# Ordering of the Pool engine's operand splits for the attention groups against the TensorEngine's score matmuls

A Trainium2 kernel in raw Bass, reviewed for correctness before it was run.

## The reference

~~~python
import math
import jax, jax.numpy as jnp
from jax import lax
import numpy as np
D_MODEL = 1024
BATCH = 1
SEQ = 512
DEPTH = 2
GRID_W = 64
CTX_LEN = 256
MLA_HEADS = 8
MLA_NOPE = 64
MLA_ROPE = 32
MLA_QK = MLA_NOPE + MLA_ROPE
MLA_V = 64
MLA_Q_RANK = 768
MLA_KV_RANK = 256
MLA_WIDTH = MLA_HEADS * MLA_V
MLA_SCALE = 1.0 / math.sqrt(MLA_QK)
NA_HEADS = 4
NA_HEAD_DIM = 64
NA_WIDTH = NA_HEADS * NA_HEAD_DIM
NA_WIN_R = 8
NA_WIN_C = 16
NA_SCALE = 1.0 / math.sqrt(NA_HEAD_DIM)
POOL_WINDOWS = (2, 4, 8, 16)
POOL_GROUPS = 4
POOL_GROUP_DIM = 64
POOL_WIDTH = POOL_GROUPS * POOL_GROUP_DIM
MIX_WIDTH = MLA_WIDTH + NA_WIDTH + POOL_WIDTH
IN_COLS = MLA_Q_RANK + MLA_KV_RANK + MLA_ROPE + 3 * NA_WIDTH + POOL_WIDTH
D_FF = 2816
N_MOD = 9
ROPE_BASE = 10000.0
Q_BLOCK = 128
EPS = 1e-6
kernel_name = "hybrid_mla_natten_pool_macaron_dit"
def rms_norm(x, gain=None):
    xf = x.astype(jnp.float32)
    y = xf * lax.rsqrt(jnp.mean(xf * xf, axis=-1, keepdims=True) + EPS)
    if gain is not None:
        y = y * gain.astype(jnp.float32)
    return y.astype(x.dtype)
def modulate(h, shift, scale):
    return h * (1.0 + scale) + shift
def swiglu(h, w_gate, w_up, w_down):
    return (jax.nn.silu(h @ w_gate) * (h @ w_up)) @ w_down
def split_cols(z):
    sizes = (MLA_Q_RANK, MLA_KV_RANK, MLA_ROPE, NA_WIDTH, NA_WIDTH, NA_WIDTH, POOL_WIDTH)
    idx, acc = [], 0
    for s in sizes[:-1]:
        acc += s
        idx.append(acc)
    return jnp.split(z, idx, axis=-1)
def axial_rope_tables(n_tok):
    t = jnp.arange(n_tok, dtype=jnp.int32)
    row = (t // GRID_W).astype(jnp.float32)
    col = (t % GRID_W).astype(jnp.float32)
    axis_dim = MLA_ROPE // 2
    inv_freq = ROPE_BASE ** (-jnp.arange(0, axis_dim, 2, dtype=jnp.float32) / axis_dim)
    ar = row[:, None, None] * inv_freq
    ac = col[:, None, None] * inv_freq
    return (jnp.cos(ar), jnp.sin(ar), jnp.cos(ac), jnp.sin(ac))
def rotate(x, cos, sin):
    h = x.shape[-1] // 2
    x1, x2 = x[..., :h], x[..., h:]
    cos = cos.astype(x.dtype)
    sin = sin.astype(x.dtype)
    return jnp.concatenate([x1 * cos - x2 * sin, x1 * sin + x2 * cos], axis=-1)
def axial_rope(x, cos_r, sin_r, cos_c, sin_c):
    a = MLA_ROPE // 2
    return jnp.concatenate([rotate(x[..., :a], cos_r, sin_r), rotate(x[..., a:], cos_c, sin_c)], axis=-1)
def attend(q, k, v, scale):
    s = jnp.einsum('bqhd,bkhd->bhqk', q, k).astype(jnp.float32) * scale
    p = jax.nn.softmax(s, axis=-1).astype(v.dtype)
    return jnp.einsum('bhqk,bkhd->bqhd', p, v)
def blocked_attention(q, k, v, scale):
    B, N, H, Dk = q.shape
    nb = N // Q_BLOCK
    qb = q.reshape(B, nb, Q_BLOCK, H, Dk).transpose(1, 0, 2, 3, 4)
    out = lax.map(lambda qi: attend(qi, k, v, scale), qb)
    return out.transpose(1, 0, 2, 3, 4).reshape(B, N, H, v.shape[-1])
def mla_qkv(cq_in, ckv_in, kr_in, g_cq, w_q_up, g_ckv, w_kv_up, g_q, g_k, rope):
    B, N, _ = cq_in.shape
    q = (rms_norm(cq_in, g_cq) @ w_q_up).reshape(B, N, MLA_HEADS, MLA_QK)
    kv = (rms_norm(ckv_in, g_ckv) @ w_kv_up).reshape(B, N, MLA_HEADS, MLA_NOPE + MLA_V)
    k_nope, v = kv[..., :MLA_NOPE], kv[..., MLA_NOPE:]
    k_rope = jnp.broadcast_to(kr_in[:, :, None, :], (B, N, MLA_HEADS, MLA_ROPE))
    k = jnp.concatenate([k_nope, k_rope], axis=-1)
    q = rms_norm(q, g_q)
    k = rms_norm(k, g_k)
    if rope is not None:
        q = jnp.concatenate([q[..., :MLA_NOPE], axial_rope(q[..., MLA_NOPE:], *rope)], axis=-1)
        k = jnp.concatenate([k[..., :MLA_NOPE], axial_rope(k[..., MLA_NOPE:], *rope)], axis=-1)
    return q, k, v
def na_qkv(q_in, k_in, v_in, g_q, g_k):
    B, N, _ = q_in.shape
    shp = (B, N, NA_HEADS, NA_HEAD_DIM)
    return (rms_norm(q_in.reshape(shp), g_q), rms_norm(k_in.reshape(shp), g_k), v_in.reshape(shp))
def neighborhood_attention(q, k, v, k_ctx, v_ctx, rpb, rows):
    B, S, H, D = q.shape
    kr = min(NA_WIN_R, rows)
    kc = NA_WIN_C
    qg = q.reshape(B, rows, GRID_W, H, D)
    kg = k.reshape(B, rows, GRID_W, H, D)
    vg = v.reshape(B, rows, GRID_W, H, D)
    col = jnp.arange(GRID_W)
    col_start = jnp.clip(col - kc // 2, 0, GRID_W - kc)
    col_idx = col_start[:, None] + jnp.arange(kc)
    col_off = col_idx - col[:, None] + (NA_WIN_C - 1)
    def one_row(r):
        r0 = jnp.clip(r - kr // 2, 0, rows - kr)
        kblk = lax.dynamic_slice_in_dim(kg, r0, kr, axis=1)
        vblk = lax.dynamic_slice_in_dim(vg, r0, kr, axis=1)
        kn = kblk[:, :, col_idx]
        vn = vblk[:, :, col_idx]
        qr = lax.dynamic_index_in_dim(qg, r, axis=1, keepdims=False)
        row_off = r0 + jnp.arange(kr) - r + (NA_WIN_R - 1)
        bias = rpb[:, row_off[None, :, None], col_off[:, None, :]]
        s_loc = jnp.einsum('bwhd,brwkhd->bhwrk', qr, kn).astype(jnp.float32) * NA_SCALE
        s_loc = (s_loc + bias.astype(jnp.float32)).reshape(B, H, GRID_W, kr * kc)
        s_ctx = jnp.einsum('bwhd,bchd->bhwc', qr, k_ctx).astype(jnp.float32) * NA_SCALE
        p = jax.nn.softmax(jnp.concatenate([s_loc, s_ctx], axis=-1), axis=-1).astype(v.dtype)
        p_loc = p[..., :kr * kc].reshape(B, H, GRID_W, kr, kc)
        p_ctx = p[..., kr * kc:]
        return (jnp.einsum('bhwrk,brwkhd->bwhd', p_loc, vn)
                + jnp.einsum('bhwc,bchd->bwhd', p_ctx, v_ctx))
    out = lax.map(one_row, jnp.arange(rows))
    return out.transpose(1, 0, 2, 3, 4).reshape(B, S, H, D)
def multiscale_pool(u, w_pool, pool_scale):
    B, N, _ = u.shape
    uf = u.astype(jnp.float32)
    cs = jnp.concatenate([jnp.zeros((B, 1, POOL_WIDTH), jnp.float32), jnp.cumsum(uf, axis=1)], axis=1)
    t = jnp.arange(N)
    outs = []
    for g, w in enumerate(POOL_WINDOWS):
        lo = jnp.clip(t - w // 2, 0, N)
        hi = jnp.clip(t + w // 2, 0, N)
        seg = cs[:, :, g * POOL_GROUP_DIM:(g + 1) * POOL_GROUP_DIM]
        cnt = (hi - lo).astype(jnp.float32)[None, :, None]
        outs.append((seg[:, hi] - seg[:, lo]) / cnt - uf[..., g * POOL_GROUP_DIM:(g + 1) * POOL_GROUP_DIM])
    pooled = jnp.stack(outs, axis=2).astype(u.dtype)
    y = jnp.einsum('bngc,gcd->bngd', pooled, w_pool)
    return y.reshape(B, N, POOL_WIDTH) * pool_scale
def token_mixing(hx, hc, w_in, g_cq, w_q_up, g_ckv, w_kv_up, g_mla_q, g_mla_k,
                 g_na_q, g_na_k, na_rpb, w_pool, pool_scale, w_out, rope, rows, need_ctx):
    B, S, _ = hx.shape
    C = hc.shape[1]
    zx = split_cols(hx @ w_in)
    zc = split_cols(hc @ w_in)
    qa_x, ka_x, va_x = mla_qkv(zx[0], zx[1], zx[2], g_cq, w_q_up, g_ckv, w_kv_up, g_mla_q, g_mla_k, rope)
    qa_c, ka_c, va_c = mla_qkv(zc[0], zc[1], zc[2], g_cq, w_q_up, g_ckv, w_kv_up, g_mla_q, g_mla_k, None)
    ya_x = blocked_attention(qa_x, jnp.concatenate([ka_c, ka_x], axis=1),
                             jnp.concatenate([va_c, va_x], axis=1), MLA_SCALE).reshape(B, S, MLA_WIDTH)
    qb_x, kb_x, vb_x = na_qkv(zx[3], zx[4], zx[5], g_na_q, g_na_k)
    qb_c, kb_c, vb_c = na_qkv(zc[3], zc[4], zc[5], g_na_q, g_na_k)
    yb_x = neighborhood_attention(qb_x, kb_x, vb_x, kb_c, vb_c, na_rpb, rows).reshape(B, S, NA_WIDTH)
    yc_x = multiscale_pool(zx[6], w_pool, pool_scale)
    out_x = jnp.concatenate([ya_x, yb_x, yc_x], axis=-1) @ w_out
    if not need_ctx:
        return out_x, None
    ya_c = attend(qa_c, ka_c, va_c, MLA_SCALE).reshape(B, C, MLA_WIDTH)
    yb_c = attend(qb_c, kb_c, vb_c, NA_SCALE).reshape(B, C, NA_WIDTH)
    yc_c = multiscale_pool(zc[6], w_pool, pool_scale)
    out_c = jnp.concatenate([ya_c, yb_c, yc_c], axis=-1) @ w_out
    return out_x, out_c
def setup_inputs(seed: int = 0) -> dict:
    key = jax.random.key(seed)
    ks = jax.random.split(key, 24)
    f32 = jnp.float32
    L = DEPTH
    def nrm(k, shape, s):
        return jax.random.normal(k, shape, f32) * s
    return {
        "x": nrm(ks[0], (BATCH, SEQ, D_MODEL), 1.0),
        "c": nrm(ks[1], (BATCH, D_MODEL), 1.0),
        "ctx": nrm(ks[2], (BATCH, CTX_LEN, D_MODEL), 1.0),
        "c_ctx": nrm(ks[3], (D_MODEL,), 1.0),
        "w_mod": nrm(ks[4], (L, D_MODEL, N_MOD * D_MODEL), 0.5 * D_MODEL ** -0.5),
        "b_mod": nrm(ks[5], (L, N_MOD * D_MODEL), 0.02),
        "w_ffn_gate": nrm(ks[6], (L, 2, D_MODEL, D_FF), D_MODEL ** -0.5),
        "w_ffn_up": nrm(ks[7], (L, 2, D_MODEL, D_FF), D_MODEL ** -0.5),
        "w_ffn_down": nrm(ks[8], (L, 2, D_FF, D_MODEL), D_FF ** -0.5),
        "w_in": nrm(ks[9], (L, D_MODEL, IN_COLS), D_MODEL ** -0.5),
        "g_cq": 1.0 + nrm(ks[10], (L, MLA_Q_RANK), 0.05),
        "w_q_up": nrm(ks[11], (L, MLA_Q_RANK, MLA_HEADS * MLA_QK), MLA_Q_RANK ** -0.5),
        "g_ckv": 1.0 + nrm(ks[12], (L, MLA_KV_RANK), 0.05),
        "w_kv_up": nrm(ks[13], (L, MLA_KV_RANK, MLA_HEADS * (MLA_NOPE + MLA_V)), MLA_KV_RANK ** -0.5),
        "g_mla_q": 1.0 + nrm(ks[14], (L, MLA_QK), 0.05),
        "g_mla_k": 1.0 + nrm(ks[15], (L, MLA_QK), 0.05),
        "g_na_q": 1.0 + nrm(ks[16], (L, NA_HEAD_DIM), 0.05),
        "g_na_k": 1.0 + nrm(ks[17], (L, NA_HEAD_DIM), 0.05),
        "na_rpb": nrm(ks[18], (L, NA_HEADS, 2 * NA_WIN_R - 1, 2 * NA_WIN_C - 1), 0.1),
        "w_pool": nrm(ks[19], (L, POOL_GROUPS, POOL_GROUP_DIM, POOL_GROUP_DIM), POOL_GROUP_DIM ** -0.5),
        "pool_scale": 1.0 + nrm(ks[20], (L, POOL_WIDTH), 0.05),
        "w_out": nrm(ks[21], (L, MIX_WIDTH, D_MODEL), MIX_WIDTH ** -0.5),
    }
def reference(x, c, ctx, c_ctx, w_mod, b_mod, w_ffn_gate, w_ffn_up, w_ffn_down, w_in,
              g_cq, w_q_up, g_ckv, w_kv_up, g_mla_q, g_mla_k, g_na_q, g_na_k, na_rpb,
              w_pool, pool_scale, w_out):
    B, S, D = x.shape
    rows = S // GRID_W
    rope = axial_rope_tables(S)
    xc = ctx
    for l in range(DEPTH):
        last = l == DEPTH - 1
        mx = (jax.nn.silu(c) @ w_mod[l] + b_mod[l]).reshape(B, N_MOD, 1, D)
        mc = (jax.nn.silu(c_ctx) @ w_mod[l] + b_mod[l]).reshape(1, N_MOD, 1, D)
        x = x + 0.5 * mx[:, 2] * swiglu(modulate(rms_norm(x), mx[:, 0], mx[:, 1]),
                                        w_ffn_gate[l, 0], w_ffn_up[l, 0], w_ffn_down[l, 0])
        xc = xc + 0.5 * mc[:, 2] * swiglu(modulate(rms_norm(xc), mc[:, 0], mc[:, 1]),
                                          w_ffn_gate[l, 0], w_ffn_up[l, 0], w_ffn_down[l, 0])
        yx, yc = token_mixing(modulate(rms_norm(x), mx[:, 3], mx[:, 4]),
                              modulate(rms_norm(xc), mc[:, 3], mc[:, 4]),
                              w_in[l], g_cq[l], w_q_up[l], g_ckv[l], w_kv_up[l], g_mla_q[l], g_mla_k[l],
                              g_na_q[l], g_na_k[l], na_rpb[l], w_pool[l], pool_scale[l], w_out[l],
                              rope, rows, not last)
        x = x + mx[:, 5] * yx
        x = x + 0.5 * mx[:, 8] * swiglu(modulate(rms_norm(x), mx[:, 6], mx[:, 7]),
                                        w_ffn_gate[l, 1], w_ffn_up[l, 1], w_ffn_down[l, 1])
        if not last:
            xc = xc + mc[:, 5] * yc
            xc = xc + 0.5 * mc[:, 8] * swiglu(modulate(rms_norm(xc), mc[:, 6], mc[:, 7]),
                                              w_ffn_gate[l, 1], w_ffn_up[l, 1], w_ffn_down[l, 1])
    return x
_drawn_inputs = setup_inputs
def setup_inputs(seed=0):
    import zlib
    import numpy as np
    out = dict(_drawn_inputs(seed))
    spreads = {}
    factors = {'ctx': 3.042,
     'g_cq': 8.0,
     'g_ckv': 8.0,
     'g_mla_q': 8.0,
     'g_mla_k': 8.0,
     'g_na_q': 8.0,
     'g_na_k': 8.0,
     'na_rpb': 25.055,
     'pool_scale': 5.949}
    for name, (base, spread) in spreads.items():
        noise = np.random.default_rng([zlib.crc32(name.encode()), seed]).standard_normal(out[name].shape)
        drawn = base * np.exp(spread * noise) if base else spread * noise
        out[name] = __import__('jax').numpy.asarray(drawn.astype(out[name].dtype))
    for name, factor in factors.items():
        out[name] = (out[name] * factor).astype(out[name].dtype)
    return out
~~~

## The kernel before

This version failed with a data race:

~~~text
RaceCondition: Single-core race (core 0)
WRITE(qs_hi1_104) without proper synchronization with prior op READ(ck_hi_82) which is PE instruction #4691, but this WRITE is only synchronized with PE instructions through #4686.
Prior Instruction I-4497 :  PE Matmult out=[dt.float32@pair0_set+512:[[1024, 128], [1, 512]]] in=[dt.float32r@reg_lo_55_set+512:[[4608, 128], [1, 512]], dt.float32r@ck_hi_82_set+512:[[1536, 128], [1, 128]]] start_tensor_calc=False stop_tensor_calc=False tile_size=(128, 128) tile_position=(0, 0) 
Current Instruction I-1322 :  PL TensorCopy out=[dt.float32r@qs_hi1_104_set:[[768, 96], [1, 768]]] in=[dt.float32@q_f_75_set+768:[[6144, 96], [1, 768]]]  update:S[a_hi]++1
~~~

Parts that the change does not touch are left out, as marked.

~~~python
from contextlib import ExitStack
import numpy as np
import concourse.bass as bass
from concourse import mybir
F32 = mybir.dt.float32
F32R = mybir.dt.float32r
ALU = mybir.AluOpType
ACT = mybir.ActivationFunctionType
AX_X = mybir.AxisListType.X
P = 128
D_MODEL = 1024
KD = D_MODEL // P
SEQ, CTX = 512, 256
TOK = SEQ + CTX
PARTS = ((0, SEQ), (SEQ, TOK))
DEPTH = 2
GRID_W = 64
MLA_HEADS, NOPE, ROPE, V_DIM = 8, 64, 32, 64
QK = NOPE + ROPE
Q_RANK, KV_RANK = 768, 256
MLA_SCALE = QK ** -0.5
NA_HEADS, NA_DIM, WIN_R, WIN_C = 4, 64, 8, 16
NA_WIDTH = NA_HEADS * NA_DIM
NA_SCALE = NA_DIM ** -0.5
POOL_G = 4
D_FF = 2816
HALF = D_FF // P // 2
N_MOD = 9
MOD_TILES = N_MOD * KD
EPS = 1e-6
NEG = -1.0e30
C_Q, C_KV, C_KR = 0, Q_RANK, Q_RANK + KV_RANK
C_QN = C_KR + ROPE
C_KN, C_VN, C_POOL = C_QN + NA_WIDTH, C_QN + 2 * NA_WIDTH, C_QN + 3 * NA_WIDTH
RPB_R, RPB_C = 2 * WIN_R - 1, 2 * WIN_C - 1
BIAS_SLOTS = RPB_R - 1
STATS = 6
V_BMOD, V_GCQ, V_GCKV, V_PSC, V_GQ, V_GK, V_GNQ, V_GNK, V_C = 0, 72, 78, 80, 82, 83, 84, 85, 86
PAD = 8
POOLW = PAD + CTX + PAD + SEQ + PAD
MIX_ORDER = [("pool", 0), ("cq", 0), ("cq", 1), ("cq", 2), ("wpool", 0), ("pool", 1), ("cq", 3), ("cq", 4), ("cq", 5),
             ("wpool", 1), ("ckv", 0), ("ckv", 1)]
MIX_COL = {"pool": C_POOL, "cq": C_Q, "ckv": C_KV}
# ... lines 44 to 51 left out
MIX_FEATURES = _n
# ... lines 53 to 59 left out
UNITS = [units_of(l) for l in range(DEPTH)]
KQ, KKV = Q_RANK // P, KV_RANK // P
HALF_Q = MLA_HEADS // 2 * QK
KV_COLS = MLA_HEADS * (NOPE + V_DIM)
VN_PITCH = NA_WIDTH + ROPE
WREG = 2 * 2304
PIECES = [("qn", KD, 2560, NA_WIDTH, c * P, P) for c in range(2)] + [("kn", KD, 0, NA_WIDTH, c * P, P) for c in range(2)] + \
# ... lines 67 to 69 left out
T_P = len(MIX_ORDER)
T_WO = T_P + len(PIECES)
PIECE_OF = {"qn": (0, 2, 2560, NA_WIDTH, NA_WIDTH, KD), "kn": (2, 4, 0, NA_WIDTH, NA_WIDTH, KD),
            "vn": (4, 7, 2304, VN_PITCH, VN_PITCH, KD), "q0": (7, 9, 0, HALF_Q, HALF_Q, KQ),
            "q1": (9, 11, 2304, HALF_Q, HALF_Q, KQ), "kv": (11, 13, 0, KV_COLS, KV_COLS, KKV)}
SPLIT_AT = {("qn", 0, 0): 2, ("qn", 0, 1): 3, ("kn", 0, 0): 4, ("kn", 0, 1): 5, ("kn", 0, 2): 6, ("vn", 0, 0): 7,
            ("vn", 0, 1): 8, ("q", 0, 0): 9, ("q", 0, 1): 10, ("q", 1, 0): 11, ("q", 1, 1): 12}
REGION_AFTER = {2: ("ckv", 1), 4: "qn", 7: "kn", 9: "vn", 11: "q0"}
FF_TILES = 2 * (2 * HALF + KD)
WIDTHS = []
FF_T0, FF_O0, MIX_T0, MIX_O0 = [], [], [], []
N_START = SEQ // P + CTX // P + 2
# ... lines 82 to 94 left out
N_TILES, O_END = len(WIDTHS), _o
# ... lines 96 to 123 left out
START_MOD = 2 * KD
MOD_GROUP = 4
FF_SEGS = [
# ... lines 127 to 131 left out
def last_pair(inst, half):
    return max((v0 + b - 1 for _, b, _, v0 in FF_SEGS[inst][half] if v0 is not None), default=None)
FF_EXTRA = [[19, 31], [None] * 2, [None] * 2, [None] * 2]
def program(nc, x, c, ctx_in, c_ctx, w_mod, b_mod, w_gate, w_up, w_down, w_in, g_cq, w_q_up, g_ckv, w_kv_up,
            g_mla_q, g_mla_k, g_na_q, g_na_k, na_rpb, w_pool, pool_scale, w_out,
            k_ident, k_cos, k_sin, k_invcnt, out, na_bias):
    with ExitStack() as ctx:
        def sem(name):
            return ctx.enter_context(nc.semaphore(name))
# ... lines 141 to 185 left out
        RQ, RK = Q_RANK // P, KV_RANK // P
# ... lines 187 to 240 left out
        pair = [ctx.enter_context(nc.psum_tensor(f"pair{i}", [P, 1024], F32)) for i in range(2)]
        pmid = ctx.enter_context(nc.psum_tensor("pmid", [P, 1024], F32))
        psum2 = ctx.enter_context(nc.psum_tensor("psum2", [P, 1024], F32))
# ... lines 244 to 274 left out
        a_hi, a_lo, v_hi_done = sem("a_hi"), sem("a_lo"), sem("v_hi_done")
        a_s, a_max, a_exp, a_rsum, a_copied, a_t, a_pth, a_ptl, a_pv, a_out = (
            sem(f"a_{k}") for k in ("s", "max", "exp", "rsum", "copied", "t", "pth", "ptl", "pv", "out"))
        a_added = sem("a_added")
        bias_hi_done, bias_lo_done, ident_ready = sem("bias_hi_done"), sem("bias_lo_done"), sem("ident_ready")
# ... lines 280 to 382 left out
        def norm_scale(eng, q, k):
            n, (b0, _) = norms[q], norm_bases(q)
            if k == 0:
                eng.wait_ge(n_bc, q + 1)
                eng.wait_ge(n_acc, n["adds"])
            if b0 + max(0, k - 1):
                eng.wait_ge(n_lo, b0 + max(0, k - 1))
            for p, (a, b) in enumerate(PARTS):
                if a >= n["w"]:
# ... lines 392 to 431 left out
        X_NORM = {}
# ... lines 433 to 475 left out
        MOD_ORDER = [1, 3, 0, 2]
# ... lines 477 to 511 left out
        NEXT_BLOCK = {0: (0, 1), 1: (1, 0), 2: (1, 1)}
# ... lines 513 to 686 left out
        def last_unit(l, key):
            return max(u for u, unit in enumerate(UNITS[l]) if unit_key(unit) == key)
        def first_unit(l, kind):
            return min(u for u, unit in enumerate(UNITS[l]) if unit[0] == kind)
        TURNS = {"qn": 1, "kn": 1, "vn": 0, "q": 1, "kv": 2}
        NORMED, TURN_AT, EV_DVE, EV_ACT, Q_UNITS, TURN_EV = [[], []], [[], []], [0], [0], [0], [[], []]
# ... lines 693 to 710 left out
        BANKS = [pmid[:, 0:512], pmid[:, 512:1024], psum2[:, 0:512], psum2[:, 512:1024]]
        C_READS = 5
        def turn_bank(l, u, b=0):
            return BANKS[(TURN_AT[l][u] - TURN_AT[l][0] + b) % 4]
        def mod_pairs_before(l):
            lasts = [last_pair(i, half) for i in range(2 * l + 1) for half in range(2)] + \
                [v for i in range(2 * l + 1) for v in FF_EXTRA[i]]
            return max(v for v in lasts if v is not None) + 1 - PAIR_0
        def unit_product(eng, l, u):
            kind, g, t = UNITS[l][u]
# ... lines 721 to 839 left out
        def mix_sp(eng, l):
# ... lines 841 to 852 left out
            for i in range(2):
                for j in range(2):
                    if i:
                        eng.wait_ge(a_s, ATT_C0[l] + 4 * nb + (nb // 2) * j + SEQ // P)
                    eng.dma_start(na_tt[:, j, :], na_bias[l, 2 * i + j]).then_inc(tt_loaded[j], 16)
            eng.wait_ge(a_s, ATT_C0[l] + group_first(l, MLA_HEADS + 1))
            for j in range(2):
                wo_load(eng, l, Nth(j, 1, MIX_T0[l] + T_WO), wo_first)
            eng.wait_ge(a_out, (ATT_C0[l] + 6 * nb) // 2)
            for i in steps(eng, 1, KD // 2):
                for j in range(2):
# ... lines 864 to 1142 left out
        PARTS_TURNED = [0, 5 + 3 * 2 * (SEQ // P)]
# ... lines 1144 to 1212 left out
                src, cur, lo, hi = pu, 0, begin, POOLW
                for reach in ((1, 1) if c == 0 else (1, 1, 2, 4)):
                    back, ahead = (1, 0) if src is pu else (reach, reach)
                    lo, hi = lo + back, hi - ahead
                    eng.tensor_tensor(ps[cur][:, lo:hi], src[:, lo - back:hi - back], src[:, lo + ahead:hi + ahead],
                                      ALU.add).then_inc(pool_step, 1)
                    done += 1
                    eng.wait_ge(pool_step, done)
                    src, cur = ps[cur], 1 - cur
                eng.wait_ge(inv_loaded, 16 * (2 * l + c + 1))
                a, b = begin + PAD, POOLW - PAD
                for g in range(2):
                    r = slice(g * 64, g * 64 + 64)
                    eng.tensor_tensor(ps[0][r, a:b], ps[g][r, a:b], inv_cnt[r, a:b], ALU.mult).then_inc(pool_step, 1)
                    done += 1
                eng.wait_ge(pool_step, done)
                eng.tensor_tensor(ps[0][:, a:b], ps[0][:, a:b], pu[:, a:b], ALU.subtract).then_inc(pool_step, 1)
                done += 1
            turn_tables(eng, l)
            turn_keys(eng, l)
            turn_queries(eng, l)
            attention_pool(eng, l)
        def att_chunks(l):
            return 12 if l < DEPTH - 1 else 8
        ATT_C0 = [0, 6 * 12]
        ATT_SPLITS = 22
        def chunk_info(l, c):
            pair_n, c = divmod(c, att_chunks(l))
            per = att_chunks(l) // 2
            j, q0 = c // per, (c % per) * P
            kind, i = ("mla", pair_n) if pair_n < 4 else ("na", pair_n - 4)
            return kind, i, j, q0, (PARTS if q0 < SEQ else PARTS[1:])
        def n_chunks(l):
            return 6 * att_chunks(l)
        def att_group(l, c):
            kind, i, j, q0, _ = chunk_info(l, c)
            return (2 * i + j, q0 == 0) if kind == "mla" else (MLA_HEADS + i, q0 == 0 and j == 0)
        def group_first(l, g):
            per = att_chunks(l) // 2
            return g * per if g < MLA_HEADS else (MLA_HEADS + 2 * (g - MLA_HEADS)) * per
        GROUPS = MLA_HEADS + 2
        def splits(g, w=TOK):
            qh, ql, kh, kl = att_set[g % 2]
            if g < MLA_HEADS:
                return 2 * g, [(q_f[0:QK, g, 0:w], qh[0:QK, 0:w], ql[0:QK, 0:w]), (k_f[0:QK, g, :], kh[0:QK, :], kl[0:QK, :])]
            i = g - MLA_HEADS
            values = vn_f[:, :, i * P:(i + 1) * P].rearrange("p k (j d) -> p k j d", j=2)
            return 2 * MLA_HEADS + 3 * i, [(na_f[:, i, 0:w], qh[:, 0:w], ql[:, 0:w]), (na_f[:, i + 2, :], kh[:, :], kl[:, :]),
                                           (values, vn_both[i][:, :, :, 0:NA_DIM], vn_both[i][:, :, :, NA_DIM:])]
        def biased(l, c):
            kind, _, _, q0, _ = chunk_info(l, c)
            return kind == "na" and q0 < SEQ
        def bias_tables(l, c):
            kind, i, j, _, _ = chunk_info(l, c)
            return 4 * l + 2 * i + j + 1
        def bias_at(l, s):
            nb = att_chunks(l)
            per = nb // 2
            return {2: (0, 0), 4: (0, 1), 4 * nb + per + 2: (1, 0), 5 * nb + 2: (1, 1)}.get(s)
        def latent_parts(l, c):
            return sum(1 for layer in range(l + 1) for x in range(c if layer == l else n_chunks(layer))
                       if chunk_info(layer, x)[3] < SEQ)
        Y_ORDER = [0, 1, 2, 3, 6, 7, 4, 5]
        def y_split_at(l, s):
            pair_n, at = divmod(s, att_chunks(l))
            return {1: [0], 2: [1], 3: [2], 4: [3, 6, 7], 5: [4]}.get(pair_n, []) if at == 7 else []
        def y_done(l, k):
            return (ATT_C0[l] + (k + 1) * att_chunks(l)) // 2
        def y_src(k, w):
            return y_f[:, k, 0:w] if k < 6 else yp_f[:, k - 6, 0:w]
        def y_hi(eng, l, k):
            w = y_cols(l)[-1][1]
            eng.activation(h_hi[:, k, 0:w], y_src(k, w), ACT.Copy).then_inc(y_hi_done, 1)
        def wait_if(eng, semaphore, value):
            if value > 0:
                eng.wait_ge(semaphore, value)
        def attention_pe(eng, l):
            c0, n = ATT_C0[l], n_chunks(l)
            for u in (len(UNITS[l]) - 2, len(UNITS[l]) - 1):
                eng.wait_ge(acc_free[uo(l, u).odd], read_out(uo(l, u)))
            eng.wait_ge(ev_act, EV_ACT[l + 1])
            eng.wait_ge(ident_ready, 1)
            for s in range(n + 4):
                if s < n:
                    kind, i, j, q0, keys = chunk_info(l, s)
                    g, new = att_group(l, s)
                    qh, ql, kh, kl = att_set[g % 2]
                    rows = slice(0, QK) if kind == "mla" else slice(j * NA_DIM, (j + 1) * NA_DIM)
                    if new:
                        eng.wait_ge(a_lo, ATT_SPLITS * l + splits(g)[0] + len(splits(g)[1]))
                    wait_if(eng, a_exp, c0 + s - 1)
                    if biased(l, s):
                        eng.wait_ge(bias_lo_done, bias_tables(l, s))
                    for a, b in keys:
                        dst, q = pair[s % 2][:, a:b], slice(q0, q0 + P)
                        eng.matmul(dst, qh[rows, q], kh[rows, a:b], start=True, stop=False)
                        eng.matmul(dst, qh[rows, q], kl[rows, a:b], start=False, stop=False)
                        if biased(l, s) and a == 0:
                            first = (BIAS_SLOTS // 2 - 1 - 2 * (q0 // P)) * GRID_W
                            for table in (na_hi, na_lo):
                                eng.matmul(dst, ident_r[:, :], table[:, j, first:first + SEQ], start=False, stop=False)
                        last = eng.matmul(dst, ql[rows, q], kh[rows, a:b], start=False, stop=True)
                    last.then_inc(a_s, 1)
                if 2 <= s < n + 2:
                    c = s - 2
                    keys = chunk_info(l, c)[4]
                    eng.wait_ge(a_exp, c0 + c + 1)
                    for part, (a, b) in enumerate(PARTS):
                        if a < keys[0][0]:
                            continue
                        if part == 0:
                            wait_if(eng, a_latent_lo, latent_parts(l, c))
                        else:
                            wait_if(eng, a_ptl, c0 + c)
                        for k in range(a // P, b // P):
                            last = eng.transpose(pmid[:, k * P:(k + 1) * P], prob[:, c % 3, k * P:(k + 1) * P], ident[:, :])
                        last.then_inc((a_latent_t, a_t)[part], 1)
                if s >= 4:
                    b, part = (s - 4) // 2, s % 2
                    kind, i, j, q0, keys = chunk_info(l, 2 * b)
                    kc = [k for k in range(TOK // P) if k * P >= keys[0][0]]
                    if part == 0:
                        eng.wait_ge(a_ptl, c0 + 2 * b + 2)
                        wait_if(eng, a_out, c0 // 2 + b - 1)
                        eng.wait_ge(a_rsum, c0 + 2 * b + 2)
                        for h in range(2):
                            at = (b % 2) * 512 + (2 + h) * P
                            eng.matmul(psum2[:, at:at + P], stat[:, (2 * b + h) % STATS, 2:3].broadcast_to([P, P]),
                                       ident[:, :], start=True, stop=True)
                    vals = v_both[:, :, 2 * i + j, :] if kind == "mla" else vn_both[i][:, :, j, :]
                    dst = psum2[:, (b % 2) * 512:(b % 2) * 512 + 2 * P].rearrange("p (c q) -> p c q", c=2)
                    slots = slice(2 * (b % 2), 2 * (b % 2) + 2)
                    for k in kc[:len(kc) // 2] if part == 0 else kc[len(kc) // 2:]:
                        ph, pl = pt_hi[:, k, slots, :], pt_lo[:, k, slots, :]
                        first, end = k == kc[0], k == kc[-1]
                        if first:
                            eng.matmul(dst, vals[:, k, :], ph, start=True, stop=False)
                        last = eng.matmul(dst[0:V_DIM], vals[:, k, 0:V_DIM], pl, start=False, stop=False)
                        if not first:
                            last = eng.matmul(dst, vals[:, k, :], ph, start=False, stop=end)
                    if part:
                        last.then_inc(a_pv, 1)
        def attention_split_hi(eng, l, g, which=slice(None)):
            for src, hi, lo in splits(g, q_width(l))[1][which]:
                eng.activation(hi, src, ACT.Copy).then_inc(a_hi, 1)
        def attention_act(eng, l):
            c0, n = ATT_C0[l], n_chunks(l)
            eng.wait_ge(ev_dve, EV_DVE[l + 1])
            for s in range(n + 5):
                for k in y_split_at(l, s):
                    if k < 6:
                        eng.wait_ge(a_out, y_done(l, k))
                    y_hi(eng, l, k)
                if 2 <= s < n + 2:
                    c = s - 2
                    if c >= 4:
                        eng.wait_ge(a_pv, c0 // 2 + (c - 4) // 2 + 1)
                    for a, b in chunk_info(l, c)[4]:
                        if a == 0:
                            eng.wait_ge(a_latent_t, latent_parts(l, c) + 1)
                        else:
                            eng.wait_ge(a_t, c0 + c + 1)
                        eng.activation(pt_hi[:, a // P:b // P, c % 4, :],
                                       pmid[:, a:b].rearrange("p (k q) -> p k q", q=P),
                                       ACT.Copy).then_inc(a_latent_hi if a == 0 else a_pth, 1)
                if s >= 5 and s % 2 and s < n + 4:
                    b = (s - 5) // 2
                    kind, i, j, q0, _ = chunk_info(l, 2 * b)
                    r, other, bank = slice(j * 64, j * 64 + 64), slice(64 - j * 64, 128 - j * 64), (b % 2) * 512
                    eng.wait_ge(a_pv, c0 // 2 + b + 1)
                    eng.activation(y_f[r, i if kind == "mla" else 4 + i, q0:q0 + 2 * P], psum2[other, bank:bank + 2 * P],
                                   ACT.Copy).then_inc(a_copied, 1)
                if s < n:
                    kind, i, j, q0, keys = chunk_info(l, s)
                    a, b = keys[0][0], TOK
                    eng.wait_ge(a_max, c0 + s + 1)
                    wait_if(eng, a_t, c0 + s - 2)
                    eng.activation(prob[:, s % 3, a:b], pair[s % 2][:, a:b], ACT.Exp, bias=stat[:, s % STATS, 0:1], accum_out=stat[:, s % STATS, 1:2]).then_inc(a_exp, 1)
                if bias_at(l, s):
                    i, j = bias_at(l, s)
                    eng.wait_ge(tt_loaded[j], 16 * (2 * l + i + 1))
                    eng.activation(na_hi[:, j, :], na_tt[:, j, :], ACT.Copy).then_inc(bias_hi_done, 1)
                g, new = att_group(l, s - 2) if 2 <= s < n + 2 else (0, False)
                if new and g + 1 < GROUPS:
                    attention_split_hi(eng, l, g + 1, slice(2, 3))
        def attention_pool(eng, l):
            n, w = n_chunks(l), y_cols(l)[-1][1]
            def split(g):
                first, operands = splits(g, w)
                for m, (src, hi, lo) in enumerate(operands):
                    if g == 0 and m == 1:
                        continue
                    if g and m < 2:
                        eng.tensor_copy(hi, src).then_inc(a_hi, 1)
                    eng.wait_ge(a_hi, ATT_SPLITS * l + first + m + 1)
                    eng.tensor_tensor(lo, src, hi.bitcast(F32), ALU.subtract).then_inc(a_lo, 1)
            split(0)
            for s in range(n):
                g, new = att_group(l, s)
                if new and g + 1 < GROUPS:
                    wait_if(eng, a_s, ATT_C0[l] + s)
                    split(g + 1)
                for k in y_split_at(l, s):
                    eng.wait_ge(y_hi_done, KD * l + Y_ORDER.index(k) + 1)
                    eng.tensor_tensor(h_lo[:, k, 0:w], y_src(k, w), h_hi[:, k, 0:w].bitcast(F32), ALU.subtract)\
                       .then_inc(y_lo_done, 1)
        def attention_dve(eng, l):
            c0, n = ATT_C0[l], n_chunks(l)
            src, hi, lo = splits(0)[1][1]
            eng.wait_ge(a_hi, ATT_SPLITS * l + 2)
            eng.tensor_tensor(lo, src, hi.bitcast(F32), ALU.subtract).then_inc(a_lo, 1)
            for s in range(n + 5):
                if s < n:
                    a, b = chunk_info(l, s)[4][0][0], TOK
                    eng.wait_ge(a_s, c0 + s + 1)
                    eng.tensor_reduce(stat[:, s % STATS, 0:1], pair[s % 2][:, a:b], AX_X, ALU.max, negate=True).then_inc(a_max, 1)
                if s >= 6 and s % 2 == 0:
                    b = (s - 6) // 2
                    kind, i, j, q0, _ = chunk_info(l, 2 * b)
                    r, bank = slice(j * 64, j * 64 + 64), (b % 2) * 512
                    y = y_f[r, i if kind == "mla" else 4 + i, q0:q0 + 2 * P]
                    eng.wait_ge(a_copied, c0 // 2 + b + 1)
                    eng.tensor_tensor(y, y, psum2[r, bank:bank + 2 * P], ALU.add).then_inc(a_added, 1)
                    eng.wait_ge(a_added, c0 // 2 + b + 1)
                    eng.tensor_tensor(y, y, psum2[r, bank + 2 * P:bank + 4 * P], ALU.mult).then_inc(a_out, 1)
                if bias_at(l, s):
                    i, j = bias_at(l, s)
                    eng.wait_ge(bias_hi_done, 4 * l + 2 * i + j + 1)
                    eng.tensor_tensor(na_lo[:, j, :], na_tt[:, j, :], na_hi[:, j, :].bitcast(F32), ALU.subtract)\
                       .then_inc(bias_lo_done, 1)
                if 2 <= s < n + 2:
                    c = s - 2
                    for a, b in chunk_info(l, c)[4]:
                        if a == 0:
                            eng.wait_ge(a_latent_hi, latent_parts(l, c) + 1)
                        else:
                            eng.wait_ge(a_pth, c0 + c + 1)
                        eng.tensor_tensor(pt_lo[:, a // P:b // P, c % 4, :],
                                          pmid[:, a:b].rearrange("p (k q) -> p k q", q=P),
                                          pt_hi[:, a // P:b // P, c % 4, :].bitcast(F32), ALU.subtract)\
                           .then_inc(a_latent_lo if a == 0 else a_ptl, 1)
                if 1 <= s <= n and s % 2 == 0:
                    c = s - 1
                    eng.wait_ge(a_exp, c0 + c + 1)
                    if c >= STATS:
                        eng.wait_ge(a_pv, c0 // 2 + (c - STATS) // 2 + 1)
                    two = slice((c - 1) % STATS, (c - 1) % STATS + 2)
                    eng.reciprocal(stat[:, two, 2:3], stat[:, two, 1:2]).then_inc(a_rsum, 2)
        blocks = ["ff0", "mix0", "ff1", "ff2", "mix1", "ff3"]
        bias_dmas = 2 * (DEPTH * NA_HEADS + WIN_C - 1)
        o_final = O_END
        block = ctx.enter_context(nc.Block())
        def first_mod_load(eng, n):
            cols = slice(n * MOD_GROUP * P, (n + 1) * MOD_GROUP * P)
            eng.dma_start(mod_first[:, :, cols], w_mod[0].rearrange("(k p) m -> p k m", p=P)[:, :, cols])\
               .then_inc(mod_first_loaded[n], 16)
        @block.sync
        def _(sp):
            sp.dma_start(ident[:, :], k_ident).then_inc(const_loaded, 16)
            sp.wait_ge(vec_zero, 1)
            sp.dma_start(vrows[V_C:V_C + KD, 0, :], c.rearrange("a (k p) -> (a k) p", p=P)).then_inc(vec_loaded, 16)
            sp.dma_start(vrows[V_C + KD:V_C + 2 * KD, 0, :], c_ctx.rearrange("(k p) -> k p", p=P))\
              .then_inc(vec_loaded, 16)
            for l in range(DEPTH):
                for row, v in ((V_BMOD, b_mod), (V_GCQ, g_cq), (V_GCKV, g_ckv), (V_PSC, pool_scale)):
                    src = v[l].rearrange("(k p) -> k p", p=P)
                    sp.dma_start(vrows[row:row + src.shape[0], l, :], src).then_inc(vec_loaded, 16)
                for row, v in ((V_GQ, g_mla_q), (V_GK, g_mla_k)):
                    sp.dma_start(vrows[row:row + 1, l, 0:QK], v[l:l + 1, :]).then_inc(vec_loaded, 16)
                for row, v in ((V_GNQ, g_na_q), (V_GNK, g_na_k)):
                    for a in (0, NA_DIM):
                        sp.dma_start(vrows[row:row + 1, l, a:a + NA_DIM], v[l:l + 1, :]).then_inc(vec_loaded, 16)
            for tc in range(TOK // P):
                src = x[0, tc * P:(tc + 1) * P, :] if tc < SEQ // P else ctx_in[0, tc * P - SEQ:(tc + 1) * P - SEQ, :]
                sp.dma_start(x_rows[:, tc, :], src).then_inc(x_loaded, 16)
            for dst, src in ((cos_t, k_cos), (sin_t, k_sin)):
                sp.dma_start(dst[:, :, :], src).then_inc(table_loaded, 16)
            for l in range(DEPTH):
                for which, v in enumerate((g_mla_q, g_mla_k)):
                    row = v[l, NOPE:QK]
                    sp.dma_start(gain_r[:, l, which, :], bass.AP(row.tensor, row.offset, [[0, P], [1, ROPE]]))\
                      .then_inc(table_loaded, 16)
            for n in range(0, START_MOD // MOD_GROUP, 2):
                first_mod_load(sp, n)
            first_loads(sp, blocks[0])
            for b, following in zip(blocks, blocks[1:] + [None]):
                if b[:2] == "ff":
                    ff_sp(sp, int(b[2]), following)
                else:
                    mix_sp(sp, int(b[3]))
                    first_loads(sp, following)
            for tc in range(SEQ // P):
                sp.wait_ge(out_staged, tc + 1)
                sp.dma_start(out[0, tc * P:(tc + 1) * P, :], out_rows[:, tc % 2, :]).then_inc(out_stored[tc % 2], 16)
            for j in range(2):
                sp.wait_ge(out_stored[j], 16 * (SEQ // P // 2))
        N_VEC = 2 + DEPTH * 10
        @block.gpsimd
        def _(pool):
            pool.memset(vrows[:, :, :], 0.0).then_inc(vec_zero, 1)
            pool.memset(ones[:, :], 1.0).then_inc(const_set, 1)
            pool.memset(eps[:, :], EPS).then_inc(const_set, 1)
            pool.memset(neg[:, :], NEG).then_inc(bias_neg, 1)
            pool.wait_ge(bias_neg, 1)
            pool.wait_ge(mod_done, START_MOD // MOD_GROUP)
            fill = na_bias.rearrange("l h p (a n) -> a (l h) p n", a=2)
            for half in range(2):
                for i in steps(pool, 0, DEPTH * NA_HEADS):
                    pool.dma_start(fill[half, i], neg[:, :]).then_inc(bias_filled, 16)
            pool.wait_ge(bias_filled, 16 * 2 * DEPTH * NA_HEADS)
            windows = na_bias.rearrange("l h (a q) (s c) -> a (l h) q s c", a=2, c=GRID_W)
            table = na_rpb.rearrange("l h r c -> (l h) r c")
            heads = DEPTH * NA_HEADS
            for par in range(2):
                slots = slice(1 - par, 1 - par + BIAS_SLOTS)
                for lh in steps(pool, 0, heads):
                    first, n = WIN_C // 2, GRID_W - WIN_C + 1
                    at = windows[par, lh, first, 0, 0]
                    dst = bass.AP(at.tensor, at.offset, [[BIAS_SLOTS * GRID_W + 1, n], [GRID_W, BIAS_SLOTS], [1, WIN_C]])
                    row = table[lh, slots, WIN_C - 1 - WIN_C // 2:2 * WIN_C - 1 - WIN_C // 2]
                    src = bass.AP(row.tensor, row.offset, [[0, n], [RPB_C, BIAS_SLOTS], [1, WIN_C]])
                    pool.dma_start(dst, src).then_inc(bias_stored, 16)
                for cq, start in [(q, 0) for q in range(WIN_C // 2)] + \
                        [(q, GRID_W - WIN_C) for q in range(GRID_W - WIN_C // 2 + 1, GRID_W)]:
                    off = start - cq + WIN_C - 1
                    pool.dma_start(windows[par, :, cq, :, start:start + WIN_C], table[:, slots, off:off + WIN_C])\
                        .then_inc(bias_stored, 16)
            for b in blocks:
                if b[:3] == "mix":
                    mix_pool(pool, int(b[3]))
        @block.tensor
        def _(pe):
            pe.wait_ge(const_loaded, 16)
            pe.wait_ge(vec_loaded, 16 * N_VEC)
            for l in range(DEPTH):
                pe.transpose(pair[l][:, 0:P], vrows[:, l, :], ident[:, :]).then_inc(acc_done, 1)
            pe.wait_ge(cs_ready, 2)
            for n in MOD_ORDER[:2]:
                mod_product(pe, n)
            pe.wait_ge(x_loaded, 16 * (TOK // P))
            for tc in range(TOK // P):
                o = 2 + tc
                pe.wait_ge(acc_free[o % 2], o // 2)
                for k in range(KD):
                    last = pe.transpose(pair[o % 2][:, k * P:(k + 1) * P], x_rows[:, tc, k * P:(k + 1) * P],
                                        ident[:, :])
                last.then_inc(acc_done, 1)
            pe.wait_ge(const_set, 2)
            for n in MOD_ORDER[2:]:
                mod_product(pe, n)
            mod_turn(pe)
            for b in blocks:
                if b[:2] == "ff":
                    inst = int(b[2])
                    x_norm_pe(pe, X_NORM[inst // 2, 2 * (inst % 2)])
                    ff_pe(pe, inst)
                else:
                    mix_pe(pe, int(b[3]))
            for tc in range(SEQ // P):
                o = o_final + tc
                if tc == 0:
                    for e in (0, 1):
                        pe.wait_ge(acc_free[(o_final + e) % 2], (o_final + e) // 2)
                pe.wait_ge(acc_free[o % 2], o // 2)
                for k in range(KD):
                    last = pe.transpose(pair[o % 2][:, k * P:(k + 1) * P], xT[:, k, tc * P:(tc + 1) * P],
                                        ident[:, :])
                last.then_inc(acc_done, 1)
        @block.scalar
        def _(act):
            for n in range(1, START_MOD // MOD_GROUP, 2):
                first_mod_load(act, n)
            act.wait_ge(const_loaded, 16)
            act.activation(ident_r[:, :], ident[:, :], ACT.Copy).then_inc(ident_ready, 1)
            act.wait_ge(acc_free[0], 1)
            for j in range(2):
                act.activation(cs[:, :, j], vecs[:, 0, V_C + j * KD:V_C + (j + 1) * KD], ACT.Silu).then_inc(cs_ready, 1)
            act.wait_ge(const_set, 2)
            for o in range(DEPTH, N_START):
                act.wait_ge(acc_free[o % 2], o // 2 + 1)
            for k in range(KD):
                norm_square(act, X_NORM[0, 0], Nth(k, 0, k))
            for n in MOD_ORDER[1::2]:
                mod_row_wait(act, n)
                act.activation(mod_rows[0:2, n, :], mod_row_ps[n], ACT.Copy).then_inc(mod_row_act, 1)
            for t in range(2):
                split_hi(act, Nth(t, 1, 0), WIDTHS[t], None)
            for b in blocks:
                if b[:2] == "ff":
                    inst = int(b[2])
                    x_norm_act(act, X_NORM[inst // 2, 2 * (inst % 2)])
                    ff_act(act, inst)
                else:
                    if b == "mix0":
                        act.wait_ge(bias_filled, 16 * 2 * DEPTH * NA_HEADS)
                    mix_act(act, int(b[3]))
        @block.vector
        def _(dve):
            for l in range(DEPTH):
                dve.wait_ge(acc_done, l + 1)
                dve.tensor_copy(vecs[:, l, :], pair[l][:, 0:P]).then_inc(acc_free[l], 1)
# ... lines 1614 to 1655 left out
_INS = ["x", "c", "ctx", "c_ctx", "w_mod", "b_mod", "w_ffn_gate", "w_ffn_up", "w_ffn_down", "w_in", "g_cq", "w_q_up",
# ... lines 1657 to 1677 left out
def kernel(**inputs):
# ... lines 1679 to 1682 left out
    for name, value in [(n, inputs[n]) for n in _INS] + list(constants().items()):
        a = np.ascontiguousarray(value)
        arrays[f"in_{name}"] = a
        args.append(nc.dram_tensor(f"in_{name}", a.shape, mybir.dt.from_np(a.dtype), kind="ExternalInput").ap())
    args.append(nc.dram_tensor("out", (1, SEQ, D_MODEL), F32, kind="ExternalOutput").ap())
    args.append(nc.dram_tensor("na_bias", (DEPTH, NA_HEADS, P, BIAS_SLOTS * GRID_W), F32, kind="Internal").ap())
# ... lines 1689 to 1691 left out
~~~

## The change

The Pool engine prepares the next attention group's query and key operands while the TensorEngine works on the current group. It copies each operand to a rounded `hi` part and subtracts to get a `lo` part, in one of two alternating buffer sets. The change makes Pool wait for at least the first score chunk of the layer before it fills the second set. By then the projection matmuls that read the memory underneath have finished, and later groups keep the wait they had.

~~~diff
--- before.py
+++ after.py
@@ -1409,9 +1409,9 @@
             split(0)
             for s in range(n):
                 g, new = att_group(l, s)
                 if new and g + 1 < GROUPS:
-                    wait_if(eng, a_s, ATT_C0[l] + s)
+                    eng.wait_ge(a_s, ATT_C0[l] + max(s, 1))
                     split(g + 1)
                 for k in y_split_at(l, s):
                     eng.wait_ge(y_hi_done, KD * l + Y_ORDER.index(k) + 1)
                     eng.tensor_tensor(h_lo[:, k, 0:w], y_src(k, w), h_hi[:, k, 0:w].bitcast(F32), ALU.subtract)\
~~~

## The check

The check is the build for the chip, then a run in the instruction-level simulator with its race detector on. The run must end, and the outputs must be finite and agree with the reference within bounds. The ways it can end:

A. it passes
B. a data race: two accesses to the same memory (SBUF, PSUM or DRAM) that nothing orders, a PSUM bank conflict among them
C. a semaphore race: a wait that different increments can meet, or an increment or clear that is not ordered with a wait and can change what the wait sees
D. deadlock or hang: instructions wait on each other for ever, whether the build finds the cycle, the simulator stops, or the run times out
E. NaN or inf turns up in an output or on the way
F. wrong values: finite, but they differ from the reference by more than the check allows
G. a read of memory that was never written or still holds another tile's data, or an access out of bounds
H. the build refuses the kernel: no space, an operand or instruction that the hardware rules do not allow, or a check of the builder such as low-precision accumulation
I. the chip stops the program with an error

## The review, before the run

**The reported race.** Pool's copy for group 1 writes `qs_hi1`, which shares bytes with `ck_hi`, while kv projection matmuls still read `ck_hi`.
- At `s = 0` the old `wait_if(eng, a_s, ATT_C0[l] + s)` asked for 0 in layer 0 and emitted nothing. In layer 1 it asked for 72, which layer 0 had already supplied.
- The new wait asks for 1 and 73. Those values come only from `last.then_inc(a_s, 1)` on chunk 0 of the same layer.
- PE issues that matmul after every unit product, and matmuls complete in order. All `ck_hi` reads are therefore behind it, as are reads of any other latent under set 1.

**Other engines before the early write.**
- PE chunk 0 waits for `a_lo >= 22l + 2`, which needs Pool's query `lo` and DVE's key `lo`. DVE's in turn waited for `a_hi >= 22l + 2` from ACT.
- PE also waits for `ev_act` and for `acc_free` of the last two units.
- Pool thus inherits the evacuations that wrote `q_f` and `k_f`. The omitted parts of the mix programs are assumed to end with attention.

**Deadlock.** Chunk 0 needs only group 0's splits. Pool runs `split(0)` before the new wait, and DVE makes its `lo` before its loop. PE first needs `split(1)` at chunk 6 (layer 0) or 4 (layer 1). There is no cycle.

**Reuse of the sets.** At the first chunk `s` of group g, Pool writes set (g+1)%2, last read by group g-1, which ended at chunk s-1. `a_s >= c0 + s` covers that. With `s >= 1`, `max(s, 1)` changes nothing.

**Counts.**
- `a_hi` per layer: 2 from ACT for group 0, 14 from Pool for groups 1–7, then 2 from Pool and 1 from ACT for each of groups 8 and 9. The sum is 22 = `ATT_SPLITS`.
- `a_lo`: 2 + 14 + 6 = 22.
- Group 0 gains too. Previously Pool's `split(1)` could raise `a_hi` or `a_lo` to 2 in place of ACT's or DVE's increment. It now comes after PE has passed `a_lo >= 2`.

**Least trusted place: `a_hi` for groups 8 and 9.**
- Pool increments for m = 0 and 1 and waits for 17, 18 and 19. ACT adds its increment through `attention_split_hi(eng, l, g + 1, slice(2, 3))`, two steps after the preceding group starts. No wait orders ACT's increment after Pool's first two waits, so by structure ACT could meet one of them.
- In time, Pool starts at `a_s >= c0 + 7*per`. Two copies and one subtract of up to 768 columns take about 4 µs: the subtract about 1.7 µs at 2.6 cycles per element, the copies under 1 µs each.
- ACT must first finish the exp of chunk `7*per + 2`, which needs three more score chunks with their transposes, products and exps, roughly 6 µs or more. The executed order should be Pool, Pool, ACT.
- If ACT did come first, the subtract would still follow the copy on Pool. The Trainium skill's GPSIMD page says each core works on its own 16 partitions in both. A strict semaphore check could still object.

**Other points.**
- Pool reads its own `hi` only behind an `a_hi` wait.
- The `lo` of the neighbourhood values waits for all three increments, so it needs ACT's `hi`.
- PE reads `hi` only after the matching `a_lo`.
- Pool's y splits wait on `y_hi_done`, as before.
- Numerics: the copy writes float32r and the subtract uses that rounded value. This assumes Pool rounds as ACT does. Shapes are unchanged, and the previous build already reached this copy.

Chances: A 0.70, B 0.09, C 0.12, D 0.02, E 0.01, F 0.04, G 0.01, H 0.005, I 0.005.

Forecast: A

## The result

The version failed with a semaphore race.

~~~text
SemaphoreRace: Activation (I-13394) increments semaphore 173:a_hi from 18 to 19 and is not ordered after Pool (I-1378)'s wait for it >= 17, which can be met by Pool (I-1376) (incremented it to 17) and also by this update: on hardware the wait may pass after either.
~~~

## The repair

A later version passed the same check. Against the failing version:

~~~diff
--- before.py
+++ after.py
@@ -269,19 +269,19 @@
         u_sq, u_sum, u_std, u_rec, u_t = (sem(f"u_{k}") for k in ("sq", "sum", "std", "rec", "t"))
         k_summed, k_refined = sem("k_summed"), sem("k_refined")
         kr_out, kr_sq, kr_sum, kr_turn = (sem(f"kr_{k}") for k in ("out", "sq", "sum", "turn"))
         q_part, q_turned, k_staged = sem("q_part"), sem("q_turned"), sem("k_staged")
         ev_dve, ev_act = sem("ev_dve"), sem("ev_act")
         w_loaded_pool = sem("w_loaded_pool")
         a_hi, a_lo, v_hi_done = sem("a_hi"), sem("a_lo"), sem("v_hi_done")
         a_s, a_max, a_exp, a_rsum, a_copied, a_t, a_pth, a_ptl, a_pv, a_out = (
             sem(f"a_{k}") for k in ("s", "max", "exp", "rsum", "copied", "t", "pth", "ptl", "pv", "out"))
-        a_added = sem("a_added")
+        a_added, a_vn = sem("a_added"), sem("a_vn")
         bias_hi_done, bias_lo_done, ident_ready = sem("bias_hi_done"), sem("bias_lo_done"), sem("ident_ready")
         a_latent_t, a_latent_hi, a_latent_lo = (sem(f"a_latent_{k}") for k in ("t", "hi", "lo"))
         tt_loaded = [sem("tt_loaded0"), sem("tt_loaded1")]
         y_hi_done, y_lo_done, y_last_done = sem("y_hi_done"), sem("y_lo_done"), sem("y_last_done")
         s_lo_done = sem("s_lo_done")
         out_staged, out_stored = sem("out_staged"), [sem("out_stored0"), sem("out_stored1")]
         def load(eng, t, src, dst):
             if not (t.stride == 0 and t.const < 2):
                 eng.wait_ge(w_lo_done, t.n(-1))
@@ -1387,45 +1387,48 @@
                     a, b = keys[0][0], TOK
                     eng.wait_ge(a_max, c0 + s + 1)
                     wait_if(eng, a_t, c0 + s - 2)
                     eng.activation(prob[:, s % 3, a:b], pair[s % 2][:, a:b], ACT.Exp, bias=stat[:, s % STATS, 0:1], accum_out=stat[:, s % STATS, 1:2]).then_inc(a_exp, 1)
                 if bias_at(l, s):
                     i, j = bias_at(l, s)
                     eng.wait_ge(tt_loaded[j], 16 * (2 * l + i + 1))
                     eng.activation(na_hi[:, j, :], na_tt[:, j, :], ACT.Copy).then_inc(bias_hi_done, 1)
                 g, new = att_group(l, s - 2) if 2 <= s < n + 2 else (0, False)
-                if new and g + 1 < GROUPS:
-                    attention_split_hi(eng, l, g + 1, slice(2, 3))
+                for src, hi, lo in splits(g + 1)[1][2:] if new and g + 1 < GROUPS else []:
+                    eng.activation(hi, src, ACT.Copy).then_inc(a_vn, 1)
         def attention_pool(eng, l):
             n, w = n_chunks(l), y_cols(l)[-1][1]
             def split(g):
                 first, operands = splits(g, w)
                 for m, (src, hi, lo) in enumerate(operands):
                     if g == 0 and m == 1:
                         continue
                     if g and m < 2:
                         eng.tensor_copy(hi, src).then_inc(a_hi, 1)
-                    eng.wait_ge(a_hi, ATT_SPLITS * l + first + m + 1)
+                    if m < 2:
+                        eng.wait_ge(a_hi, 2 * GROUPS * l + 2 * g + m + 1)
+                    else:
+                        eng.wait_ge(a_vn, 2 * l + g - MLA_HEADS + 1)
                     eng.tensor_tensor(lo, src, hi.bitcast(F32), ALU.subtract).then_inc(a_lo, 1)
             split(0)
             for s in range(n):
                 g, new = att_group(l, s)
                 if new and g + 1 < GROUPS:
                     eng.wait_ge(a_s, ATT_C0[l] + max(s, 1))
                     split(g + 1)
                 for k in y_split_at(l, s):
                     eng.wait_ge(y_hi_done, KD * l + Y_ORDER.index(k) + 1)
                     eng.tensor_tensor(h_lo[:, k, 0:w], y_src(k, w), h_hi[:, k, 0:w].bitcast(F32), ALU.subtract)\
                        .then_inc(y_lo_done, 1)
         def attention_dve(eng, l):
             c0, n = ATT_C0[l], n_chunks(l)
             src, hi, lo = splits(0)[1][1]
-            eng.wait_ge(a_hi, ATT_SPLITS * l + 2)
+            eng.wait_ge(a_hi, 2 * GROUPS * l + 2)
             eng.tensor_tensor(lo, src, hi.bitcast(F32), ALU.subtract).then_inc(a_lo, 1)
             for s in range(n + 5):
                 if s < n:
                     a, b = chunk_info(l, s)[4][0][0], TOK
                     eng.wait_ge(a_s, c0 + s + 1)
                     eng.tensor_reduce(stat[:, s % STATS, 0:1], pair[s % 2][:, a:b], AX_X, ALU.max, negate=True).then_inc(a_max, 1)
                 if s >= 6 and s % 2 == 0:
                     b = (s - 6) // 2
                     kind, i, j, q0, _ = chunk_info(l, 2 * b)
~~~

## Which parts matter

Each of these was run through the same check:

- only the part of the repair at lines 278 to 278 (from `a_added = sem("a_added")`) of the failing version: failed with a semaphore race, as before
- only the part of the repair at lines 1422 to 1422 (from `eng.wait_ge(a_hi, ATT_SPLITS * l + 2)`) of the failing version: failed with a semaphore race, as before
- the repair without its part at lines 1396 to 1397 (from `if new and g + 1 < GROUPS:`) of the failing version: failed with a semaphore race, as before
- the repair without its part at lines 1407 to 1407 (from `eng.wait_ge(a_hi, ATT_SPLITS * l + first + m + 1)`) of the failing version: deadlocked ("DeadlockException: Deadlock detected! / simulate(): machine quiescent with 22 timeline(s) still parked — deadlock: /   core 0 I-13425: parked on SemWait { wait: SyncWait { sync_type: semaphore, id: 181, ant_name: Some("a_t"), wait_mode: sem_ge_imm, wait_value: Some(47), wait_reg: None }, receive_overhead_ns: 8 }")
- the repair without its part at lines 1422 to 1422 (from `eng.wait_ge(a_hi, ATT_SPLITS * l + 2)`) of the failing version: deadlocked ("DeadlockException: Deadlock detected! / simulate(): machine quiescent with 24 timeline(s) still parked — deadlock: /   core 0 I-10322: parked on SemWait { wait: SyncWait { sync_type: semaphore, id: 174, ant_name: Some("a_lo"), wait_mode: sem_ge_imm, wait_value: Some(24), wait_reg: None }, receive_overhead_ns: 12 }")

## Why

**The fault.** In groups 8 and 9, two engines raise `a_hi` with nothing ordering one behind the other's waits.
- Pool raises it with `eng.tensor_copy(hi, src).then_inc(a_hi, 1)` for m = 0 and 1.
- ACT raises it for the neighbourhood values through `attention_split_hi(eng, l, g + 1, slice(2, 3))`.
- Pool waits after each part with `eng.wait_ge(a_hi, ATT_SPLITS * l + first + m + 1)`.

**The arithmetic.** For layer 0 and group 8, `first` is 2 * 8 = 16, so Pool waits for 17, 18 and 19. Its first copy takes the count to 17, which is meant to meet the first wait. An ACT increment arriving early would meet that wait as well.

**The missing order.** With 12 chunks per pair in layer 0, group 7 starts at chunk 42.
- Pool runs `split(8)` in its step s = 42.
- ACT issues the values copy in step s = 44, because it tests `att_group(l, s - 2)`. By then it has waited for `a_max >= 45`, which through DVE rests on `a_s >= 45`.
- PE at that point has passed no `a_lo` wait later than group 7's, for 14 + 2 = 16. It first asks for group 8's `a_lo` at chunk 48.

No chain therefore leads from Pool's wait for 17 to ACT's increment. The message says ACT moved the count from 18 to 19, so Pool's two copies came first in that run. The checker objects to the missing order.

**Relation to the change.** `max(s, 1)` does not cause this. The lines at fault are unchanged. The earlier version stopped at a race on group 1's operand, and the new wait let the run reach group 8.

**What removes it.** ACT's values copies move to a semaphore of their own, `a_vn`, which only ACT raises in the code shown. From group 1 on, `a_hi` is then raised only by Pool, so its waits have one source. This is a cure, because the second way to meet the wait is gone.
- The ACT line is necessary: the repair without it fails with the semaphore race as before.
- The Pool wait must follow. Without it, Pool still waits for `a_hi >= 19` for group 8's values, while its own copies bring the count only to 18. PE at step 48 waits for `a_lo` = 19 before it issues the transposes that raise `a_t` to 47. That fits the parked wait on `a_t` 47, which ACT reaches in its step 48.
- The DVE wait must be renumbered. `a_hi` now counts 20 per layer, so layer 1 has 22 after ACT's two copies for group 0. The old wait asks for 24. Pool could add more only after `a_s >= 73`, PE's first chunk of layer 1. PE reaches that chunk only after `a_lo >= 24`, which needs DVE's subtract. The parked wait on `a_lo` 24 matches.

The declaration alone, or the DVE line alone, leaves the semaphore race. The DVE line and the new count in the Pool wait are thus bookkeeping that the new numbering requires. `ATT_SPLITS` stays right for `a_lo`, which still rises by 22 per layer.

**Not settled.** The message names only the wait for 17. By the code, the wait for 18, group 9's first two waits and the same waits in layer 1 have the same form, but no run reports them. The two main lines together, without the DVE line, amount to the deadlocked run. No smaller passing set is shown.

## On a chip

By the message, the wait may pass on hardware after either increment; whether that would do harm is not settled. An early ACT increment could let Pool's subtract start before its own copy has completed; the Trainium skill's GPSIMD page reports stale reads when the partitions were written by a different core, and here each core reads the partitions it wrote, a case on which the page gives no measurement. The run itself had Pool, Pool, ACT, and no value is shown to be wrong.

## The review in hindsight

The review found the exact place, counts and engines, then chose A with C at 0.12. It wrote that "No wait orders ACT's increment after Pool's first two waits, so by structure ACT could meet one of them", which is the fault.

The step that went wrong was to weigh this by time: "The executed order should be Pool, Pool, ACT." That order was right, as the message's 18 to 19 shows, but it was beside the point. The check's own description of a semaphore race is a wait that different increments can meet, or an increment that is not ordered with a wait and can change what the wait sees. Neither depends on which engine arrives first.

The remark that "A strict semaphore check could still object" was left at a small chance. The sound closing step was to let the missing order decide the forecast. PE does not ask for group 8's `a_lo` until chunk 48, so no wait chain in the code shown leads from Pool's first two waits into ACT's step 44.

The findings on the `ck_hi` race, the reuse of the sets, the counts of 22 and the absence of deadlock were consistent with the run as far as it went, which was layer 0, group 8's splits.

## What to carry to other kernels

When two engines increment one semaphore, find, for every wait on it that is not meant to count a given increment of the other engine but could be met by it in place of one that it counts, a chain of waits that holds that increment back. A timing estimate is no such chain, and this check fails the kernel even when the run takes the expected order. Moving one producer's increments to a semaphore of their own removed the ambiguity here, but every wait on the old one must then be recounted over all layers: each of the two waits left at the old count gave a deadlock. A change that clears one reported fault may only let the run reach the next one in unchanged code.
